# A change to a kernel

A Trainium2 kernel in Tile for eight cores. Each change is traced through the code before it is run; then its result is given, and at the end why.

## The inputs

From the reference program:

~~~python
D_MODEL = 1024
BATCH = 1
SEQ = 1024
DEPTH = 1
D_MIX = D_MODEL
D_LRU = D_MIX // 2
LRU_BLOCKS = 8
LRU_BLOCK = D_LRU // LRU_BLOCKS
LRU_C = 8.0
CONV_W = 4
CONV_LEFT = 2
N_ATT_HEADS = 4
D_ATT = D_MIX - D_LRU
HEAD_DV = D_ATT // N_ATT_HEADS
HEAD_DK = HEAD_DV // 2
QK_W = N_ATT_HEADS * 2 * HEAD_DK
D_IN_PROJ = 2 * D_LRU + 2 * QK_W + D_ATT
SPLITS = [D_LRU, 2 * D_LRU, 2 * D_LRU + QK_W, 2 * D_LRU + 2 * QK_W]
N_BUCKETS = 32
MAX_DISTANCE = 128
Q_BLOCK = 128
N_EXPERTS = 16
EC_FACTOR = 2
D_FF_EXPERT = D_MODEL
EPS = 1e-6
kernel_name = 'hybrid_rglru_diffattn_ecmoe_block'
_drawn_inputs = setup_float32
def setup_float32(seed: int = 0) -> dict:
    key = jax.random.key(0)
    ks = jax.random.split(key, 26)
    f32 = jnp.float32
    def nrm(k, shape, fan_in):
        return jax.random.normal(k, shape, f32) * (fan_in ** -0.5)
    def gain(k, shape):
        return 1.0 + 0.02 * jax.random.normal(k, shape, f32)
    a0 = jax.random.uniform(ks[12], (DEPTH, 2, D_LRU), f32, minval=0.9, maxval=0.999)
    return {
        'x': jax.random.normal(ks[0], (BATCH, SEQ, D_MODEL), f32),
        'c': jax.random.normal(ks[1], (BATCH, D_MODEL), f32),
        'w_mod': nrm(ks[2], (DEPTH, D_MODEL, 6 * D_MODEL), D_MODEL),
        'b_mod': 0.02 * jax.random.normal(ks[3], (DEPTH, 6 * D_MODEL), f32),
        'g_norm1': gain(ks[4], (DEPTH, D_MODEL)),
        'w_in': nrm(ks[5], (DEPTH, D_MODEL, D_IN_PROJ), D_MODEL),
        'conv_w': nrm(ks[6], (DEPTH, CONV_W, 1, D_LRU), CONV_W),
        'conv_b': 0.02 * jax.random.normal(ks[7], (DEPTH, D_LRU), f32),
        'lru_w_a': nrm(ks[8], (DEPTH, 2, LRU_BLOCKS, LRU_BLOCK, LRU_BLOCK), LRU_BLOCK),
        'lru_b_a': 0.1 * jax.random.normal(ks[9], (DEPTH, 2, D_LRU), f32),
        'lru_w_x': nrm(ks[10], (DEPTH, 2, LRU_BLOCKS, LRU_BLOCK, LRU_BLOCK), LRU_BLOCK),
        'lru_b_x': 0.1 * jax.random.normal(ks[11], (DEPTH, 2, D_LRU), f32),
        'lru_lambda': jnp.log(a0) - jnp.log1p(-a0),
        'g_q': gain(ks[13], (DEPTH, HEAD_DK)),
        'g_k': gain(ks[14], (DEPTH, HEAD_DK)),
        'lambda_qk': 0.1 * jax.random.normal(ks[15], (DEPTH, 4, HEAD_DK), f32),
        'g_attn_out': gain(ks[16], (DEPTH, HEAD_DV)),
        'rel_bias': 0.5 * jax.random.normal(ks[17], (N_BUCKETS, N_ATT_HEADS), f32),
        'w_out': nrm(ks[18], (DEPTH, D_MIX, D_MODEL), D_MIX),
        'g_norm2': gain(ks[19], (DEPTH, D_MODEL)),
        'w_router': nrm(ks[20], (DEPTH, D_MODEL, N_EXPERTS), D_MODEL),
        'w1': nrm(ks[21], (DEPTH, N_EXPERTS, D_MODEL, D_FF_EXPERT), D_MODEL),
        'w3': nrm(ks[22], (DEPTH, N_EXPERTS, D_MODEL, D_FF_EXPERT), D_MODEL),
        'w2': nrm(ks[23], (DEPTH, N_EXPERTS, D_FF_EXPERT, D_MODEL), D_FF_EXPERT),
    }
def setup_float32(seed=0):
    import zlib
    import numpy as np
    out = dict(_drawn_inputs(seed))
    spreads = {}
    factors = {'g_norm1': 2.941,
     'lru_b_a': 3.843,
     'g_q': 8.0,
     'g_k': 8.0,
     'lambda_qk': 5.942,
     'g_attn_out': 8.0,
     'rel_bias': 5.747,
     'g_norm2': 4.684}
    for name, (base, spread) in spreads.items():
        noise = np.random.default_rng([zlib.crc32(name.encode()), seed]).standard_normal(out[name].shape)
        drawn = base * np.exp(spread * noise) if base else spread * noise
        out[name] = jnp.asarray(drawn.astype(out[name].dtype))
    for name, factor in factors.items():
        out[name] = (out[name] * factor).astype(out[name].dtype)
    return out
def setup_inputs():
    return {k: jnp.asarray(v).astype(jnp.bfloat16) for k, v in setup_float32(0).items()}
~~~

## The kernel

This version passes the check below. Parts that the changes do not touch are left out, as marked.

~~~python
import math
import numpy as np
import concourse.bass as bass
import concourse.tile as tile
from concourse import mybir
from concourse.libnrt import PhysicalAddress
from concourse.replica_groups import get_dma_mask_from_physical, logical_to_physical_core_id
F32 = mybir.dt.float32
BF = mybir.dt.bfloat16
F16 = mybir.dt.float16
FR = mybir.dt.float32r
ALU = mybir.AluOpType
ACTF = mybir.ActivationFunctionType
AX = mybir.AxisListType
G8 = [list(range(8))]
A2A = "R p S f -> S p R f"
AG = "R p f -> S p R f"
EPS = 1e-6
THRESH = [0, 1, 2, 3, 4, 5, 6, 7, 8, 12, 16, 23, 32, 46, 64, 91]
SW = 2048
ACTJ = (3, 4, 5, 6)
GRID = float(2**23)
# ... lines 23 to 40 left out
def _bucket_onehot():
    oh = np.zeros((32, SW), np.float32)
    for i in range(SW):
        rel = i - 1023
        n = abs(rel)
        b = sum(1 for t in THRESH[1:] if n >= t)
        oh[b + (16 if rel > 0 else 0), i] = 1.0
    return oh
def kernel(tc: tile.TileContext, ins: dict, outs: list) -> None:
    nc = tc.nc
    V, S, T, PL, SP = nc.vector, nc.scalar, nc.tensor, nc.gpsimd, nc.sync
# ... lines 52 to 70 left out
    trid = nc.inline_tensor(np.tile(trih, (1, 4)).astype(bf), name="c_tri")
# ... lines 72 to 78 left out
    iotad = nc.inline_tensor(np.tile(np.arange(1024, dtype=np.float16), (128, 1)), name="c_iota")
# ... lines 80 to 84 left out
    def stream():
        cnt[0] += 1
        return f"s{cnt[0]}"
    with tc.tile_pool(name="sb", bufs=1) as pool, tc.tile_pool(
        name="ps", bufs=1, space=bass.MemoryType.PSUM
    ) as pp, tc.tile_pool(name="dr", bufs=1, space=bass.MemoryType.DRAM) as dp:
        live = []
        DEF = {"P": (0, 8), "A": (0, 1), "B": (2, 4), "C": (1, 3), "C3": (3, 3), "A2": (5, 8), "C2": (5, 8)}
        LIFE = {
# ... lines 94 to 111 left out
            **{f"fin{h}": (8, 8) for h in range(4)}, "Y0": (6, 8), "Y1": (6, 8), **{f"OB{h}": (6.7, 8) for h in range(4)},
            "CW": (0, 2), "xl0": (5, 5), "xl1": (5, 5), "xh0": (5, 5), "xh1": (5, 5), "sqx0": (5, 5), "sqx1": (5, 5), "sqx2": (5, 5), "sqx3": (5, 5), "yaT0": (4, 4), "yaT1": (4, 4), "yan0": (4, 4), "yan1": (4, 4), "on0": (4, 4), "on1": (4, 4), "od0": (4, 4), "od1": (4, 4), "wmod": (0, 0), "xo": (0, 0), "xr": (0, 0), "hT32a": (0, 0), "hT32b": (0, 0), **{f"ot{t}": (8, 8) for t in range(8)}, "WA": (0, 2), "WX": (0, 2), "xm0": (4, 6), "xm1": (4, 6), "xm2": (4, 6), "xm3": (4, 6), "oht": (0, 1),
        }
        def mk(region, name, shape, dt, parts=128):
            n = 1
            for d in shape:
                n *= d
            size = (n * mybir.dt.size(dt) + 31) // 32 * 32
            a, b = LIFE.get(name, DEF.get(region))
            off = 0
            for o, e in sorted((o, e) for o, e, x, y in live if x <= b and a <= y):
                if off + size <= o:
                    break
                off = max(off, e)
            assert off + size <= 207 * 1024, (name, off + size)
            live.append((off, off + size, a, b))
            return pool.tile([parts, *shape], dt, name=name, offset=off)
        pc = [0]
        def ps2(shape, dt=F32, parts=128):
            pc[0] += 1
            return pp.tile([parts, *shape], dt, name=f"pb{pc[0]}", tag="b2", bufs=2)
        def ps1(shape, dt=F32, parts=128):
            pc[0] += 1
            return pp.tile([parts, *shape], dt, name=f"pa{pc[0]}", tag="b1", bufs=4)
        def spin(n, alloc=None):
            d = (alloc or ps1)([512])
            for _ in range(n):
                T.matmul(d[:], pkb[:, 0, :], pkb[:].rearrange("p a b -> p (a b)"), start=True, stop=True)
        def a2a(dst, src, pattern=A2A, kind="rearrange"):
            with tc.collective(replica_groups=G8, shared_outs=[dst], sems=1, stream=stream()) as cc:
                inc = cc.remote_dma_broadcast_einops(dst, src, remote_sem=cc.sems[0], **{kind: pattern})
                cc.wait_inc(cc.sems[0], inc, acquire=[dst])
        def ag(dst, src):
            a2a(dst, src, AG, "repeat")
# ... lines 146 to 168 left out
        WA = mk("P", "WA", [128], BF)
        WX = mk("P", "WX", [128], BF)
# ... lines 171 to 180 left out
        def load_wi(c, h, trig=None):
            if trig is not None:
                PL.tensor_copy(Wi[c][h][:, 0, 0:1], trig)
            SP.dma_start(Wi[c][h][:], win[:, 4 * h : 4 * h + 4, c * 512 : (c + 1) * 512])
        oht = mk("C", "oht", [SW], BF, parts=32)
# ... lines 186 to 189 left out
        identh = mk("P", "identh", [128], F16)
        gat = mk("P", "gat", [128], BF)
        gn2 = mk("P", "gn2", [8], BF)
        wrt = mk("P", "wrt", [8, 16], BF)
# ... lines 194 to 197 left out
        for e in range(2):
            for nm in ("w1", "w3", "w2"):
                for i in range(4):
                    LIFE[f"{nm}_{e}_{i}"] = (3 if len(worder) < 7 else 4 if len(worder) < 14 else 6, 7 if e else 6.5)
                    worder.append((nm, e, i))
        def fetch(n, trig):
            for _ in range(n):
                nm, e, i = worder.pop(0)
                t = mk("P", f"{nm}_{e}_{i}", [2, 1024], BF)
                PL.tensor_copy(t[:, 0, 0:1], trig)
                SP.dma_start(t[:], ins[nm][0, e].rearrange("(k p) n -> p k n", p=128)[:, 2 * i : 2 * i + 2, :])
                wpiece[nm, e, i] = t
# ... lines 210 to 212 left out
        V.memset(onesb[:], 1.0)
        mh = mk("P", "mh", [8], F32)
        V.memset(mh[:], -0.5)
        c16 = mk("P", "c16", [1], F32)
        V.memset(c16[:], 1.0 / 16)
# ... lines 218 to 222 left out
        cf = mk("P", "cf", [8], F32)
        S.activation(cf[:], cT[:], ACTF.Tanh, scale=0.5)
        V.scalar_tensor_tensor(cf[:], cf[:], 1.0, cT[:], ALU.add, ALU.mult)
        V.tensor_scalar(cf[:], cf[:], 0.5, None, ALU.mult)
        chl = mk("P", "chl", [8, 2], BF)
        V.tensor_copy(chl[:, :, 0], cf[:])
        V.tensor_tensor(chl[:, :, 1], cf[:], chl[:, :, 0], ALU.subtract)
        lam_init = 0.8 - 0.6 * math.exp(-0.3 * 0)
        e1 = mk("P", "e1", [1], F32)
        e2 = mk("P", "e2", [1], F32)
# ... lines 233 to 236 left out
        def lambdas():
            V.tensor_tensor(lp[:], lqk[:, 0:4:2, :], lqk[:, 1:4:2, :], ALU.mult)
            V.tensor_reduce(ls[:], lp[:], AX.X, ALU.add)
            S.activation(ls[:], ls[:], ACTF.Exp)
            S.activation(e1[:], lmt[:], ACTF.Abs)
            S.activation(e1[:], e1[:], ACTF.Exp, scale=-1.0)
            S.activation(e1[:], e1[:], ACTF.Ln, bias=1.0)
            V.tensor_scalar(e2[:], lmt[:], 0.0, None, ALU.min)
            V.tensor_tensor(nlam[:], ls[:, 1:2], ls[:, 0:1], ALU.subtract)
            V.tensor_scalar(nlam[:], nlam[:], -lam_init, None, ALU.add)
            V.tensor_tensor(e2[:], e2[:], e1[:], ALU.subtract)
            V.tensor_scalar(Lh[:], e2[:], 4.0, None, ALU.mult)
        psm = ps1([6, 2])
        for k in range(8):
            for j in range(6):
                T.matmul(
                    psm[:, j, :], wmod[:, k, j * 128 : (j + 1) * 128], chl[:, k, :],
                    start=(k == 0 and j == 0), stop=(k == 7), skip_group_check=True,
                )
        xr = mk("A", "xr", [1024], F32)
        ss1 = mk("P", "ss1", [1], F32)
        S.activation(xr[:], xo[:], ACTF.Square, accum_out=ss1[:])
        V.tensor_scalar(ss1[:], ss1[:], 1.0 / 1024, EPS, ALU.mult, ALU.add)
        r1 = mk("P", "r1", [1], F32)
        PL.tensor_tensor(r1[:], ss1[:], mh[:, 0:1], ALU.pow)
        for hf in range(2):
            sl = slice(64 * hf, 64 * hf + 64)
            PL.tensor_copy(cwt[sl, 0:1], r1[sl])
            PL.dma_start(cwt[sl, :], ins["conv_w"][0, :, 0, :].rearrange("w c -> c w"))
            PL.dma_start(cbt[sl, :], ins["conv_b"][0, :].unsqueeze(1))
            PL.dma_start(WA[sl, :].rearrange("c (r d) -> c r d", r=2), ins["lru_w_a"][0, :, 0].rearrange("r c d -> c r d"))
            PL.dma_start(WX[sl, :].rearrange("c (r d) -> c r d", r=2), ins["lru_w_x"][0, :, 0].rearrange("r c d -> c r d"))
        V.tensor_scalar(xr[:], xo[:], r1[:], None, ALU.mult)
        mown = mk("P", "mown", [6], F32)
# ... lines 271 to 288 left out
        for hf in range(2):
            psr.append(ps2([1024]))
            for q in range(2):
                T.matmul(psr[hf][:, q * 512 : q * 512 + 512], rbf[:], oht[:, hf * 1024 + q * 512 : hf * 1024 + q * 512 + 512], start=True, stop=True)
        gqk = mk("P", "gqk", [64], F32)
        V.tensor_tensor(gqk[:], gqt[:], gkt[:], ALU.mult)
# ... lines 295 to 299 left out
        CW = mk("P", "CW", [4, 128], BF)
        cwf = mk("P", "cwf", [4], F32)
        V.tensor_copy(cwf[:], cwt[:])
        cbf = mk("P", "cbf", [1], F32)
        V.tensor_copy(cbf[:], cbt[:])
        mfl = mall[:].rearrange("p r j -> p (r j)")
        sh1, sc1, g1, sh2, sc2, g2 = (mfl[:, 8 * i : 8 * i + 8] for i in range(6))
# ... lines 307 to 309 left out
        for h in range(2):
            h32.append(mk("A", "hT32a" if h == 0 else "hT32b", [4, 128], F32))
            hTh.append(mk("A", f"hTh{h}", [4, 128], BF))
            hTl.append(mk("A", f"hTl{h}", [4, 128], BF))
            for k in range(4):
                kk = 4 * h + k
                if h:
                    S.activation(h32[h][:, k, :], psx[h][:, k, :], ACTF.Identity, bias=sh1[:, kk : kk + 1], scale=A1[:, kk : kk + 1])
                else:
                    V.tensor_scalar(h32[h][:, k, :], psx[h][:, k, :], A1[:, kk : kk + 1], sh1[:, kk : kk + 1], ALU.mult, ALU.add)
        S.copy(hTh[1][:], h32[1][:])
        S.copy(xT[:], pst[:])
        V.tensor_copy(hTh[0][:], h32[0][:])
        V.tensor_tensor(hTl[0][:], h32[0][:], hTh[0][:], ALU.subtract)
        V.tensor_tensor(hTl[1][:], h32[1][:], hTh[1][:], ALU.subtract)
        for w in range(4):
            V.tensor_scalar(CW[:, w, :], m64t, cwf[:, w : w + 1], None, ALU.mult)
        load_wi(2, 0, hTh[0][:, 0, 0:1])
        load_wi(2, 1, hTh[0][:, 0, 0:1])
        nat = [mk("C", f"nat{i}", [8, 128], BF) for i in range(3)]
        tr = [mk("C", f"tr{i}", [8, 128], BF) for i in range(3)]
        qf = mk("C", "qf", [8, 64], F32)
        sq5 = mk("C", "sq5", [8, 64], F32)
        ssq = mk("C", "ssq", [8], F32)
        Zr = mk("C", "Zr", [8, 128], BF)
        Qr = mk("C", "Qr", [8, 128], BF)
        K1 = mk("C", "K1", [8, 128], BF)
        K2 = mk("C", "K2", [8, 128], BF)
        Vn = mk("C", "Vn", [8, 128], F16)
        Vr = mk("C", "Vr", [8, 128], F16)
        pj = {}
        steps = [(h, part, k) for h in range(2) for part in (hTh, hTl) for k in range(4)]
        def proj(c, half, n0=0, n1=8):
            if half == 0:
                pj[c] = ps1([512])
            for n in range(8 * half + n0, 8 * half + n1):
                h, part, k = steps[n]
                T.matmul(pj[c][:], part[h][:, k, :], Wi[c][h][:, k, :], start=(n == 0), stop=(n == 15))
        def flip(src, dst, copy=S.copy):
            ps = ps1([8, 128], BF)
            for u in range(8):
                T.transpose(ps[:, u, :], src[:, u, :], identb)
            copy(dst, ps[:])
        def hilo(ps, dst):
            pv = ps[:].rearrange("p (u c) -> p u c", u=8)
            S.copy(dst[:, :, 0:64], pv)
            V.tensor_tensor(dst[:, :, 64:128], pv, dst[:, :, 0:64], ALU.subtract)
        def qkstat(ps):
            S.activation(sq5[:], ps[:].rearrange("p (u c) -> p u c", u=8), ACTF.Square)
            V.tensor_reduce(ssq[:], sq5[:], AX.X, ALU.add)
            V.tensor_scalar(ssq[:], ssq[:], 1.0 / 64, EPS, ALU.mult, ALU.add)
            PL.tensor_tensor(ssq[:], ssq[:], mh[:], ALU.pow)
        def qkscale(ps):
            V.tensor_tensor(qf[:], ps[:].rearrange("p (u c) -> p u c", u=8), ssq[:].unsqueeze(2).broadcast_to([128, 8, 64]), ALU.mult)
        def load_wo2(h, trig):
            t = WO2[h][0]
            PL.tensor_copy(t[:, 0, 0:1], trig)
            for hf in range(2):
                SP.dma_start(t[64 * hf : 64 * hf + 64, :, :], wo[256 * h : 256 * h + 256].rearrange("(n c) d -> c n d", c=64))
        sel = mk("P", "sel", [16, 128], BF, parts=48)
        iot = mk("P", "iot", [1024], F16)
        aux = mk("P", "aux", [8, 6], BF)
        trit = mk("P", "trit", [4, 128], BF)
        cwc = mk("P", "cwc", [2, 8], F32)
        gao = mk("P", "gao", [128], F32)
        def gated(t, src, trig, first=None):
            PL.tensor_copy(t[:, 0:1] if first is None else first, trig)
            SP.dma_start(t, src)
        def late_loads(i, trig):
            if i < 2:
                load_wo2(i, trig)
            elif i == 2:
                gated(sel[:], seld[:], trig[0:48], sel[:, 0, 0:1])
                gated(iot[:], iotad[:], trig)
                gated(aux[:, :, 0:2], auxd[:], trig, aux[:, 0, 0:1])
                gated(trit[:].rearrange("p a b -> p (a b)"), trid[:], trig)
                gated(cwc[:], cwd[:], trig, cwc[:, 0, 0:1])
            elif i == 3:
                gated(WOa[:], wo[512:1024].rearrange("(h c) d -> c h d", c=128), trig, WOa[:, 0, 0:1])
            elif i == 4:
                gated(gat[:], ins["g_attn_out"][0].partition_broadcast(128), trig)
                gated(gn2[:], ins["g_norm2"][0].rearrange("(k p) -> p k", p=128), trig)
                gated(wrt[:], ins["w_router"][0].rearrange("(k p) e -> p k e", p=128), trig, wrt[:, 0, 0:1])
                PL.tensor_scalar(gao[:], gat[:], 1.0 - lam_init, None, ALU.mult)
        lambdas()
        proj(0, 0)
        proj(0, 1)
        hilo(pj[0], nat[0])
        S.copy(strip[:, 1024:2048], psr[1][:])
        V.tensor_copy(strip[:, 0:1024], psr[0][:])
        sdr = dp.tile([128 * SW], BF, name="sdr")
        Tb = mk("C", "Tb", [1920], BF)
        proj(3, 0)
        flip(nat[0], tr[0][:])
        a2a(XLp[:, 2:1026].rearrange("p (r f) -> p r f", r=8), tr[0][:])
        load_wi(4, 0, nat[0][:, 0, 0:1])
        SP.dma_start(sdr[:].rearrange("(p n) -> p n", n=SW), strip[:])
        load_wi(4, 1, tr[0][:, 0, 0:1])
        SP.dma_start(
            Tb[:],
            sdr[127 : 127 + 128 * (SW - 1)].rearrange("(p n) -> p n", n=SW - 1)[:, 0:1920],
        )
        proj(3, 1)
        qkstat(pj[3])
        load_wi(1, 0, ssq[:, 0:1])
        load_wi(1, 1, ssq[:, 0:1])
        SP.dma_start(identh[:], idnh[:])
        proj(2, 0)
        psc = ps2([1024])
        for q in range(2):
            for w in range(4):
                T.matmul(psc[:, q * 512 : q * 512 + 512], CW[:, w, :], XLp[:, q * 512 + w : q * 512 + w + 512], start=(w == 0), stop=(w == 3))
        proj(2, 1)
        qkscale(pj[3])
        V.tensor_tensor(qf[:], qf[:], gqk[:].unsqueeze(1).broadcast_to([128, 8, 64]), ALU.mult)
        for i in range(2):
            V.tensor_copy(nat[0][:, :, 64 * i : 64 * i + 64], qf[:])
        V.tensor_tensor(nat[1][:, :, 0:64], qf[:], nat[0][:, :, 0:64], ALU.subtract)
        V.tensor_copy(nat[1][:, :, 64:128], nat[1][:, :, 0:64])
        xc = mk("B", "xc", [1024], F32)
        xcs = mk("B", "xcs", [1024], BF)
        S.activation(xcs[:], psc[:], ACTF.Identity, bias=cbf[:])
        late_loads(2, xcs[:, 0:1])
        V.tensor_scalar(xc[:], psc[:], cbf[:], None, ALU.add)
        qkstat(pj[2])
        V.tensor_tensor(xcs[64:128, :], xc[64:128, :], xcs[64:128, :], ALU.subtract)
        flip(nat[0], tr[0][:])
        a2a(K1[:], tr[0][:])
        flip(nat[1], tr[1][:])
        a2a(K2[:], tr[1][:])
        proj(4, 0)
        psa = ps2([1024])
        psi = ps2([1024])
        for q in range(2):
            sl = slice(q * 512, q * 512 + 512)
            T.matmul(psa[:, sl], WA[:], xcs[:, sl], start=True, stop=True)
        for q in range(2):
            sl = slice(q * 512, q * 512 + 512)
            T.matmul(psi[:, sl], WX[:], xcs[:, sl], start=True, stop=True)
        at = mk("B", "at", [1024], F32)
        ut = mk("B", "ut", [1024], F32)
        sqt = mk("B", "sqt", [1024], F32)
        gz = mk("B", "gz", [512], F32)
        gt = mk("B", "gt", [512], F32)
        S.activation(at[:], psa[:], ACTF.Tanh, bias=bah[:], scale=0.5)
        S.activation(at[:], at[:], ACTF.Exp, bias=Lh[:], scale=Lh[:])
        S.activation(sqt[:], at[:], ACTF.Square)
        S.activation(ut[:], psi[:], ACTF.Tanh, bias=bxh[:], scale=0.5)
        proj(4, 1, 0, 4)
        qkscale(pj[2])
        V.tensor_copy(nat[2][:, :, 0:64], qf[:])
        V.tensor_tensor(nat[2][:, :, 64:128], qf[:], nat[2][:, :, 0:64], ALU.subtract)
        flip(nat[2], tr[2][:], V.tensor_copy)
        a2a(Qr[:], tr[2][:])
        proj(4, 1, 4, 8)
        V.tensor_scalar(sqt[:], sqt[:], 1.0, None, ALU.min)
        S.activation(sqt[:], sqt[:], ACTF.Sqrt, bias=c16[:], scale=-1.0 / 16)
        V.tensor_copy(Vn[:, 0:8:2, :], pj[4][:].rearrange("p (h d) -> p h d", h=4))
        PL.tensor_copy(Vn[:, 1:8:2, :], Vn[:, 0:8:2, :])
        a2a(Vr[:], Vn[:])
        V.scalar_tensor_tensor(ut[:], ut[:], 1.0, xc[:], ALU.add, ALU.mult)
        proj(1, 0)
        hs = mk("B", "hs", [1024], F32)
        yl = mk("B", "yl", [512], F32)
        YS = mk("B", "YS", [8, 128], BF)
        YSf = YS[:].rearrange("p r f -> p (r f)")
        halves = [(slice(512 * q, 512 * q + 512), slice(64 * q, 64 * q + 64)) for q in range(2)]
        def lru_tail(i):
            if i == 0:
                hilo(pj[1], nat[1])
            elif i == 1:
                flip(nat[1], tr[1][:], V.tensor_copy)
                a2a(Zr[:], tr[1][:])
            elif i == 2:
                V.tensor_tensor_scan(hs[0:64, :], at[0:64, :], ut[0:64, :], 0.0, ALU.mult, ALU.add)
            elif i == 3:
                psz = ps1([512])
                Zf = Zr[:].rearrange("p r f -> p (r f)")
                for q in range(2):
                    T.matmul(psz[:], pkb[:, 2 + q, :], Zf[:, q * 512 : q * 512 + 512], start=(q == 0), stop=(q == 1))
                V.tensor_copy(gz[:], psz[:])
                PL.tensor_tensor(gt[:], gz[:], gz[:], ALU.mult)
                PL.tensor_scalar(gt[:], gt[:], 0.044715, 1.0, ALU.mult, ALU.add)
                PL.tensor_tensor(gt[:], gt[:], gz[:], ALU.mult)
            elif i == 4:
                V.tensor_tensor_scan(hs[64:128, ::-1], at[64:128, ::-1], ut[64:128, ::-1], 0.0, ALU.mult, ALU.add)
                S.activation(gt[:], gt[:], ACTF.Tanh, scale=math.sqrt(2 / math.pi))
                PL.tensor_scalar(gt[:], gt[:], 1.0, None, ALU.add)
                PL.tensor_tensor(gz[:], gt[:], gz[:], ALU.mult)
            elif i == 5:
                for qs, rows in halves:
                    V.tensor_tensor(yl[rows], hs[0:64, qs], hs[64:128, qs], ALU.add)
                V.tensor_tensor(yl[:], yl[:], gz[:], ALU.mult)
            elif i == 6:
                for qs, rows in halves:
                    S.copy(YSf[0:64, qs], yl[rows])
                for qs, rows in halves:
                    V.tensor_tensor(YSf[64:128, qs], yl[rows], YSf[0:64, qs], ALU.subtract)
                a2a(YL[:], YS[:])
        YL = mk("B", "YL", [8, 128], BF)
        Qf = Qr[:].rearrange("p r f -> p (r f)")
        K1f = K1[:].rearrange("p r f -> p (r f)")
        K2f = K2[:].rearrange("p r f -> p (r f)")
        sS = [mk("C3", f"sS{i}", [1024], F32) for i in range(2)]
        pS = [mk("C3", f"pS{i}", [8, 128], F16) for i in range(2)]
        pT = [mk("C", f"pT{i}", [8, 128], F16) for i in range(2)]
        st = [mk("C", f"st{i}", [4], F32) for i in range(8)]
        oS = mk("C", "oS", [8, 128], F32)
        def score(qt):
            b = qt % 2
            pss = ps2([1024])
            for q in range(2):
                sl = slice(q * 512, q * 512 + 512)
                T.matmul(pss[:, sl], Qf[:, qt * 128 : (qt + 1) * 128], K1f[:, sl], start=True, stop=False)
                T.matmul(pss[:, sl], Qf[:, qt * 128 : (qt + 1) * 128], K2f[:, sl], start=False, stop=True)
            y0 = 896 - 128 * qt
            V.tensor_tensor_reduce(sS[b][:], pss[:], Tb[:, y0 : y0 + 1024], 1.0, -3.0e38, ALU.add, ALU.max, st[qt][:, 0:1])
            V.tensor_scalar(st[qt][:, 1:2], st[qt][:, 0:1], -1.0, None, ALU.mult)
        def expo(qt):
            b = qt % 2
            S.activation(pS[b][:].rearrange("p r f -> p (r f)"), sS[b][:], ACTF.Exp, bias=st[qt][:, 1:2], accum_out=st[qt][:, 2:3])
        def consts1():
            A2 = mk("P", "A2", [8], F32)
            V.scalar_tensor_tensor(A2[:], sc2, 1.0, gn2[:], ALU.add, ALU.mult)
            V.tensor_scalar(A2[:], A2[:], 32.0, None, ALU.mult)
            wrA = mk("P", "wrA", [8, 16], F32)
            V.tensor_tensor(wrA[:], wrt[:], A2[:].unsqueeze(2).broadcast_to([128, 8, 16]), ALU.mult)
            sh2r = mk("P", "sh2r", [2, 8], BF)
            V.tensor_copy(sh2r[:, 0, :], sh2)
            V.tensor_tensor(sh2r[:, 1, :], sh2, sh2r[:, 0, :], ALU.subtract)
            pscb = ps2([16])
            for k in range(8):
                for i in range(2):
                    T.matmul(pscb[:], sh2r[:, i, k : k + 1].broadcast_to([128, 128]), wrt[:, k, :], start=(k == 0 and i == 0), stop=(k == 7 and i == 1))
            cB = mk("P", "cB", [16], F32)
            V.tensor_copy(cB[:], pscb[:])
            g2c = mk("P", "g2c", [8], F32)
            V.tensor_copy(g2c[:], g2)
            return A2, wrA, cB, g2c
        def consts2():
            g2r = mk("C2", "g2r", [1024], F32)
            for hf in range(2):
                psg2 = ps1([4, 128])
                for q in range(4):
                    k = hf * 4 + q
                    T.matmul(psg2[:, q, :], g2c[:, k : k + 1].broadcast_to([128, 128]), identf[:], start=True, stop=True)
                S.copy(g2r[:, hf * 512 : hf * 512 + 512], psg2[:].rearrange("p a b -> p (a b)"))
            return g2r
        def spread(qt):
            psp = ps1([8, 128], F16)
            for r in range(8):
                T.transpose(psp[:, r, :], pS[qt % 2][:, r, :], identh[:])
            return psp
        def gather_v(qt):
            pso = ps1([128])
            for r in range(8):
                T.matmul(pso[:], pT[qt % 2][:, r, :], Vr[:, r, :], start=(r == 0), stop=(r == 7))
            return pso
        score(0)
        expo(0)
        score(1)
        PL.tensor_tensor(ut[:], ut[:], sqt[:], ALU.mult)
        expo(1)
        proj(1, 1, 0, 4)
        for qt in range(9):
            if qt < 6:
                score(qt + 2)
            if qt < 8:
                psp = spread(qt)
            if qt == 0:
                proj(1, 1, 4, 8)
            if qt:
                pso = gather_v(qt - 1)
            if qt < 8:
                if qt < 6:
                    S.copy(pT[qt % 2][:], psp[:])
                else:
                    V.tensor_copy(pT[qt % 2][:], psp[:])
                V.reciprocal(st[qt][:, 3:4], st[qt][:, 2:3])
                lru_tail(qt)
            if qt:
                S.mul(oS[:, qt - 1, :], pso[:], st[qt - 1][:, 3:4])
            if qt < 6:
                expo(qt + 2)
            if qt < 4:
                late_loads((0, 1, 3, 4)[qt], st[qt][:, 3:4])
            if qt < 8:
                fetch((1, 1, 1, 1, 1, 0, 0, 0)[qt], st[qt][:, 3:4])
        Or = mk("C", "Or", [8, 128], F32)
        a2a(Or[:], oS[:])
        A2, wrA, cB, g2c = consts1()
        psA = [ps1([2, 128]) for _ in range(4)]
        for n in range(8):
            for d in range(8):
                T.matmul(
                    psA[d // 2][:, d % 2, :], WO2[n // 4][0][:, n % 4, d * 128 : (d + 1) * 128], YL[:, n, :],
                    start=(n == 0 and d % 2 == 0), stop=False, skip_group_check=True,
                )
        od = [mk("B", f"od{g}", [2, 128], F32) for g in range(2)]
        on = [mk("B", f"on{g}", [2, 128], F32) for g in range(2)]
        sso = [mk("P", f"sso{g}", [2], F32) for g in range(2)]
        yaH = [mk("B", f"yan{g}", [2, 128], BF) for g in range(2)]
        yaL = [mk("B", f"yaT{g}", [2, 128], BF) for g in range(2)]
        for g in range(2):
            V.scalar_tensor_tensor(od[g][:], Or[:, 4 * g + 1 : 4 * g + 4 : 2, :], nlam[:], Or[:, 4 * g : 4 * g + 4 : 2, :], ALU.mult, ALU.add)
            for h in range(2):
                V.scalar_tensor_tensor(on[g][:, h, :], od[g][:, h, :], 1.0, od[g][:, h, :], ALU.mult, ALU.mult, accum_out=sso[g][:, h : h + 1])
            V.tensor_scalar(sso[g][:], sso[g][:], 1.0 / 128, EPS, ALU.mult, ALU.add)
            PL.tensor_tensor(sso[g][:], sso[g][:], mh[:, 0:2], ALU.pow)
        for g in range(2):
            for h in range(2):
                V.scalar_tensor_tensor(on[g][:, h, :], od[g][:, h, :], sso[g][:, h : h + 1], gao[:], ALU.mult, ALU.mult)
            psy = ps2([2, 128])
            for h in range(2):
                T.transpose(psy[:, h, :], on[g][:, h, :], identf[:])
            S.copy(yaH[g][:], psy[:])
            if g == 0:
                yps = psy
            else:
                V.tensor_tensor(yaL[0][:], yps[:], yaH[0][:], ALU.subtract)
                V.tensor_tensor(yaL[1][:], psy[:], yaH[1][:], ALU.subtract)
        fetch(3, od[0][:, 0, 0:1])
        for g in range(2):
            for d in range(8):
                if g:
                    todo = [(yaH[1], 0), (yaH[1], 1), (yaL[1], 0), (yaL[1], 1)]
                    for part, h in todo:
                        T.matmul(
                            psA[d // 2][:, d % 2, :], WOa[:, 2 + h, d * 128 : (d + 1) * 128], part[:, h, :],
                            start=False, stop=(part is yaL[1] and h == 1), skip_group_check=True,
                        )
                else:
                    for h in range(2):
                        T.matmul(psA[d // 2][:, d % 2, :], WOa[:, h, d * 128 : (d + 1) * 128], yaH[0][:, h, :], start=False, stop=False, skip_group_check=True)
            if g == 0:
                for d in range(8):
                    for h in range(2):
                        T.matmul(psA[d // 2][:, d % 2, :], WOa[:, h, d * 128 : (d + 1) * 128], yaL[0][:, h, :], start=False, stop=False, skip_group_check=True)
            fetch(2, yaH[g][:, 0, 0:1])
        xm = [mk("P", f"xm{h}", [2, 128], F32) for h in range(4)]
# ... lines 650 to 656 left out
        for d in range(8):
            T.transpose(psn[d // 4][:, d % 4, :], xm[d // 2][:, d % 2, :], identf[:])
            T.matmul(plg[:], xm[d // 2][:, d % 2, :], wrA[:, d, :], start=(d == 0), stop=(d == 7))
            if d % 4 == 3:
                S.activation(sqx[:], psnf[d // 4], ACTF.Square, accum_out=ss2[:, d // 4 : d // 4 + 1])
        r2 = mk("P", "r2", [1], F32)
        V.scalar_tensor_tensor(r2[:], ss2[:, 0:1], 1024 * EPS, ss2[:, 1:2], ALU.add, ALU.add)
        PL.tensor_tensor(r2[:], r2[:], mh[:, 0:1], ALU.pow)
        lg = mk("P", "lg", [16], F32)
        sm = mk("P", "sm", [4], F32)
        V.scalar_tensor_tensor(lg[:], plg[:], r2[:], cB[:], ALU.mult, ALU.add)
        V.tensor_reduce(sm[:, 0:1], lg[:], AX.X, ALU.max, negate=True)
        S.activation(lg[:], lg[:], ACTF.Exp, bias=sm[:, 0:1], accum_out=sm[:, 1:2])
        V.reciprocal(sm[:, 2:3], sm[:, 1:2])
        V.tensor_scalar(lg[:], lg[:], sm[:, 2:3], GRID, ALU.mult, ALU.mult)
# ... lines 672 to 680 left out
        for h in range(2):
            S.copy(xmn[:, 4 * h : 4 * h + 4, :], psn[h][:])
        XNd = dp.tile([1024, 1024], BF, name="XNd")
        ag(XNd[:].rearrange("(r p) f -> p r f", p=128), xn[:])
# ... lines 685 to 689 left out
        def wedge(e):
            dgp[e] = ps2([8, 128])
            for q in range(2):
                T.matmul(dgp[e][:, 4 * q : 4 * q + 4, :], identb, trit[:], start=True, stop=False, skip_group_check=True)
        wedge(0)
        spin(4, ps2)
        V.tensor_copy(pr3[:, 0, :], prf)
        V.tensor_tensor(pr3[:, 1, :], prf, pr3[:, 0, :], ALU.subtract)
        V.tensor_tensor(pd[:, 0, :], prf, pr3[:, 0, :], ALU.subtract)
        V.tensor_tensor(pr3[:, 2, :], pd[:, 0, :], pr3[:, 1, :], ALU.subtract)
        pst = ps1([128], BF, parts=48)
        T.transpose(pst[:], pr3[:].rearrange("p s i -> p (s i)"), identb)
# ... lines 702 to 719 left out
        M = [[mk("C2", f"M{e}_{J}", [(7 - J) * 128], BF) for J in range(7)] for e in range(2)]
# ... lines 721 to 724 left out
        def rows(e):
            if e:
                wedge(e)
            up = ps2([8, 128])
            uq = ps1([4, 128])
            for r in range(8):
                T.matmul(up[:, r, :], sel[:, r * 2 + e, :], prT[:], start=True, stop=True)
            for r in range(4, 8):
                T.matmul(uq[:, r - 4, :], sel[:, r * 2 + e, :], prT[:], start=True, stop=True)
            for r in range(8):
                T.matmul(dgp[e][:, r, :], sel[:, r * 2 + e, :], prT[:], start=False, stop=(r % 4 == 3), skip_group_check=True)
            rp[e], rq[e] = up[:].rearrange("p r f -> p (r f)"), uq[:].rearrange("p r f -> p (r f)")
        def above(e, J):
            if J in ACTJ:
                S.activation(M[e][J][:], rq[e][:, 128 * (J - 3) :], ACTF.Sign, bias=prh[:, J, e : e + 1], scale=-1.0, accum_out=acb[:, e, J : J + 1])
            else:
                V.tensor_scalar(M[e][J][:], rp[e][:, 128 * (J + 1) :], pr[:, J, e : e + 1], None, ALU.is_le, ALU.add, accum_out=acc[:, e, J : J + 1])
        def diag(e):
            V.tensor_tensor(Md[e][:], dgp[e][:], pr[:, :, e : e + 1].broadcast_to([128, 8, 128]), ALU.is_lt)
        def count(e):
            psr = ps1([8, 1])
            for I in range(8):
                for J in range(I):
                    T.matmul(
                        psr[:, I, :], M[e][J][:, 128 * (I - J - 1) : 128 * (I - J)], (halfb if J in ACTJ else onesb)[:, 0:1],
                        start=(J == 0), stop=False,
                    )
                T.matmul(psr[:, I, :], Md[e][:, I, :], onesb[:, 0:1], start=(I == 0), stop=True)
            V.tensor_tensor(acc[:, e, :], cwc[:, 0, :], acc[:, e, :], ALU.subtract)
            V.scalar_tensor_tensor(acc[:, e, :], acb[:, e, :], -0.5, acc[:, e, :], ALU.mult, ALU.add)
            V.tensor_tensor(rk[:, e, :], acc[:, e, :], psr[:, :, 0], ALU.add)
            for r in range(8):
                (PL if r in (2, 5) else V).tensor_scalar(Sel[e][r][:], iot[:, 0:128], rk[:, e, r : r + 1], None, ALU.is_equal)
        def pick(e):
            psI = ps1([6])
            for r in range(8):
                T.matmul(psI[:], Sel[e][r][:], aux[:, r, :], start=(r == 0), stop=(r == 7))
            ic = mk("P", f"ic{e}", [6], F32)
            V.tensor_copy(ic[:], psI[:])
            V.scalar_tensor_tensor(idi[e][:], ic[:, 0:1], 128.0, ic[:, 1:2], ALU.mult, ALU.add)
            PL.indirect_dma_start(xg[e][:].rearrange("p k d -> p (k d)"), None, XNd[:], bass.IndirectOffsetOnAxis(ap=idi[e][:, 0:1], axis=0))
            V.tensor_copy(idx[:, e : e + 1], idi[e][:])
            V.tensor_tensor(gs[:, e : e + 1], ic[:, 2 + 2 * e : 3 + 2 * e], ic[:, 3 + 2 * e : 4 + 2 * e], ALU.add)
            V.tensor_scalar(gs[:, e : e + 1], gs[:, e : e + 1], 1.0 / GRID, None, ALU.mult)
        def turn(e):
            psg = [ps1([4, 128], BF) for _ in range(2)]
            for k in (0, 1, 4, 5, 2, 3, 6, 7):
                T.transpose(psg[k % 4 // 2][:, k // 4 * 2 + k % 2, :], xg[e][:, k, :], identb)
            for k in range(8):
                src, dst = psg[k % 4 // 2][:, k // 4 * 2 + k % 2, :], xe[e][k // 2][:, k % 2, :]
                if k % 4 < 2:
                    V.tensor_scalar(dst, src, A2[:, k : k + 1], sh2[:, k : k + 1], ALU.mult, ALU.add)
                else:
                    S.activation(dst, src, ACTF.Identity, bias=sh2[:, k : k + 1], scale=A2[:, k : k + 1])
        Pm = [mk("C2", f"Pm{e}", [8, 1024], BF) for e in range(2)]
        Y = [mk("A2", f"Y{e}", [8, 128], BF) for e in range(2)]
# ... lines 781 to 784 left out
        def up_proj(e, hf, q0, q1):
            if q0 == 0:
                ab[e, hf] = ps1([4, 128]), ps1([4, 128])
            for q in range(q0, q1):
                f = hf * 4 + q
                for ps, nm in zip(ab[e, hf], ("w1", "w3")):
                    for k in range(8) if q else (0, 1, 4, 5, 2, 3, 6, 7):
                        T.matmul(ps[:, q, :], wpiece[nm, e, k // 2][:, k % 2, f * 128 : (f + 1) * 128], xe[e][k // 2][:, k % 2, :], start=(k == 0), stop=(k == 7))
        def glu(e, hf):
            pa, pb = ab[e, hf]
            S.activation(th[:], pa[:], ACTF.Tanh, scale=0.5)
            V.scalar_tensor_tensor(th[:], th[:], 1.0, pa[:], ALU.add, ALU.mult)
            V.scalar_tensor_tensor(ub[e][:, hf * 4 : hf * 4 + 4, :], th[:], 0.5, pb[:], ALU.mult, ALU.mult)
        py = {}
        def down(e, f0, f1):
            for hf in range(2):
                if f0 == 0:
                    py[e, hf] = ps2([512])
                for f in range(f0, f1):
                    T.matmul(py[e, hf][:], ub[e][:, f, :], wpiece["w2", e, f // 2][:, f % 2, hf * 512 : hf * 512 + 512], start=(f == 0), stop=(f == 7))
        def weigh(e):
            for hf in range(2):
                V.scalar_tensor_tensor(
                    yb[e][:, hf * 4 : hf * 4 + 4, :].rearrange("p s f -> p (s f)"), py[e, hf][:], gs[:, e : e + 1], g2r[:, hf * 512 : hf * 512 + 512], ALU.mult, ALU.mult
                )
            a2a(Y[e][:], yb[e][:])
        def place(e, r0, r1):
            for r in range(r0, r1):
                V.tensor_scalar(Pm[e][:, r, :], iot[:], idall[:, r, e : e + 1], None, ALU.is_equal)
# ... lines 814 to 837 left out
        XR = mk("C2", "XR", [8, 128], BF)
# ... lines 839 to 858 left out
        OB = [mk("P", f"OB{h}", [2, 8, 128], BF) for h in range(4)]
        fin = [mk("P", f"fin{h}", [2, 128], BF) for h in range(4)]
        pcb = [ps1([2, 128]) for _ in range(4)]
        def merge(e, h, r):
            for t in range(2):
                tt = 2 * h + t
                T.matmul(
                    pcb[h][:, t, :], Pm[e][:, r, tt * 128 : (tt + 1) * 128], Y[e][:, r, :],
                    start=(e == 0 and r == 0 and t == 0), stop=(e == 1 and r == 7), skip_group_check=True,
                )
# ... lines 869 to 897 left out
~~~

## The check

Each version is built for the chip and then run in the instruction-level simulator with its race detector on. The run must end, and the outputs must be finite and agree with the reference within bounds. A version can fail by a data race, a semaphore race, a deadlock, NaN or inf, wrong values, a read of memory that it has not written, or a refusal by the build. The simulator fills memory that was never written with NaN and refuses most reads of bytes that still belong to an earlier tile. Tile gives a tile its slot at its first write; tiles of one tag take their slots in the order in which the code first writes them, while other ready work may be reordered; a deadlock over slots is found when the kernel is built.

## Change 1, to the kernel above

~~~diff
--- before.py
+++ after.py
@@ -386,11 +386,10 @@
                 gated(cwc[:], cwd[:], trig, cwc[:, 0, 0:1])
             elif i == 3:
                 gated(WOa[:], wo[512:1024].rearrange("(h c) d -> c h d", c=128), trig, WOa[:, 0, 0:1])
-            elif i == 4:
+            else:
                 gated(gat[:], ins["g_attn_out"][0].partition_broadcast(128), trig)
                 gated(gn2[:], ins["g_norm2"][0].rearrange("(k p) -> p k", p=128), trig)
                 gated(wrt[:], ins["w_router"][0].rearrange("(k p) e -> p k e", p=128), trig, wrt[:, 0, 0:1])
-                PL.tensor_scalar(gao[:], gat[:], 1.0 - lam_init, None, ALU.mult)
         lambdas()
         proj(0, 0)
         proj(0, 1)
@@ -411,6 +410,8 @@
         )
         proj(3, 1)
         qkstat(pj[3])
+        warm = mk("P", "warm", [1], F32)
+        S.activation(warm[:], mh[:, 0:1], ACTF.Tanh)
         load_wi(1, 0, ssq[:, 0:1])
         load_wi(1, 1, ssq[:, 0:1])
         SP.dma_start(identh[:], idnh[:])
@@ -422,30 +423,28 @@
         proj(2, 1)
         qkscale(pj[3])
         V.tensor_tensor(qf[:], qf[:], gqk[:].unsqueeze(1).broadcast_to([128, 8, 64]), ALU.mult)
-        for i in range(2):
-            V.tensor_copy(nat[0][:, :, 64 * i : 64 * i + 64], qf[:])
+        V.tensor_copy(nat[0][:, :, 0:64], qf[:])
         V.tensor_tensor(nat[1][:, :, 0:64], qf[:], nat[0][:, :, 0:64], ALU.subtract)
-        V.tensor_copy(nat[1][:, :, 64:128], nat[1][:, :, 0:64])
         xc = mk("B", "xc", [1024], F32)
         xcs = mk("B", "xcs", [1024], BF)
         S.activation(xcs[:], psc[:], ACTF.Identity, bias=cbf[:])
         late_loads(2, xcs[:, 0:1])
+        V.scalar_tensor_tensor(xcs[64:128, :], psc[64:128, :], cbf[64:128], xcs[64:128, :], ALU.add, ALU.subtract)
+        S.copy(nat[0][:, :, 64:128], qf[:])
+        S.copy(nat[1][:, :, 64:128], nat[1][:, :, 0:64])
+        qkstat(pj[2])
         V.tensor_scalar(xc[:], psc[:], cbf[:], None, ALU.add)
-        qkstat(pj[2])
-        V.tensor_tensor(xcs[64:128, :], xc[64:128, :], xcs[64:128, :], ALU.subtract)
         flip(nat[0], tr[0][:])
         a2a(K1[:], tr[0][:])
         flip(nat[1], tr[1][:])
         a2a(K2[:], tr[1][:])
-        proj(4, 0)
         psa = ps2([1024])
         psi = ps2([1024])
-        for q in range(2):
-            sl = slice(q * 512, q * 512 + 512)
-            T.matmul(psa[:, sl], WA[:], xcs[:, sl], start=True, stop=True)
-        for q in range(2):
-            sl = slice(q * 512, q * 512 + 512)
-            T.matmul(psi[:, sl], WX[:], xcs[:, sl], start=True, stop=True)
+        for ps, w in ((psa, WA), (psi, WX)):
+            for q in range(2):
+                sl = slice(q * 512, q * 512 + 512)
+                T.matmul(ps[:, sl], w[:], xcs[:, sl], start=True, stop=True)
+        proj(4, 0)
         at = mk("B", "at", [1024], F32)
         ut = mk("B", "ut", [1024], F32)
         sqt = mk("B", "sqt", [1024], F32)
@@ -455,20 +454,20 @@
         S.activation(at[:], at[:], ACTF.Exp, bias=Lh[:], scale=Lh[:])
         S.activation(sqt[:], at[:], ACTF.Square)
         S.activation(ut[:], psi[:], ACTF.Tanh, bias=bxh[:], scale=0.5)
-        proj(4, 1, 0, 4)
+        proj(4, 1, 0, 2)
         qkscale(pj[2])
         V.tensor_copy(nat[2][:, :, 0:64], qf[:])
         V.tensor_tensor(nat[2][:, :, 64:128], qf[:], nat[2][:, :, 0:64], ALU.subtract)
         flip(nat[2], tr[2][:], V.tensor_copy)
         a2a(Qr[:], tr[2][:])
-        proj(4, 1, 4, 8)
+        proj(4, 1, 2, 8)
         V.tensor_scalar(sqt[:], sqt[:], 1.0, None, ALU.min)
         S.activation(sqt[:], sqt[:], ACTF.Sqrt, bias=c16[:], scale=-1.0 / 16)
         V.tensor_copy(Vn[:, 0:8:2, :], pj[4][:].rearrange("p (h d) -> p h d", h=4))
         PL.tensor_copy(Vn[:, 1:8:2, :], Vn[:, 0:8:2, :])
         a2a(Vr[:], Vn[:])
         V.scalar_tensor_tensor(ut[:], ut[:], 1.0, xc[:], ALU.add, ALU.mult)
-        proj(1, 0)
+        proj(1, 0, 0, 6)
         hs = mk("B", "hs", [1024], F32)
         yl = mk("B", "yl", [512], F32)
         YS = mk("B", "YS", [8, 128], BF)
@@ -476,13 +475,15 @@
         halves = [(slice(512 * q, 512 * q + 512), slice(64 * q, 64 * q + 64)) for q in range(2)]
         def lru_tail(i):
             if i == 0:
+                V.tensor_tensor_scan(hs[0:64, :], at[0:64, :], ut[0:64, :], 0.0, ALU.mult, ALU.add)
+            elif i == 1:
                 hilo(pj[1], nat[1])
-            elif i == 1:
+            elif i == 2:
                 flip(nat[1], tr[1][:], V.tensor_copy)
                 a2a(Zr[:], tr[1][:])
-            elif i == 2:
-                V.tensor_tensor_scan(hs[0:64, :], at[0:64, :], ut[0:64, :], 0.0, ALU.mult, ALU.add)
             elif i == 3:
+                V.tensor_tensor_scan(hs[64:128, ::-1], at[64:128, ::-1], ut[64:128, ::-1], 0.0, ALU.mult, ALU.add)
+            elif i == 4:
                 psz = ps1([512])
                 Zf = Zr[:].rearrange("p r f -> p (r f)")
                 for q in range(2):
@@ -491,16 +492,14 @@
                 PL.tensor_tensor(gt[:], gz[:], gz[:], ALU.mult)
                 PL.tensor_scalar(gt[:], gt[:], 0.044715, 1.0, ALU.mult, ALU.add)
                 PL.tensor_tensor(gt[:], gt[:], gz[:], ALU.mult)
-            elif i == 4:
-                V.tensor_tensor_scan(hs[64:128, ::-1], at[64:128, ::-1], ut[64:128, ::-1], 0.0, ALU.mult, ALU.add)
-                S.activation(gt[:], gt[:], ACTF.Tanh, scale=math.sqrt(2 / math.pi))
-                PL.tensor_scalar(gt[:], gt[:], 1.0, None, ALU.add)
-                PL.tensor_tensor(gz[:], gt[:], gz[:], ALU.mult)
             elif i == 5:
                 for qs, rows in halves:
                     V.tensor_tensor(yl[rows], hs[0:64, qs], hs[64:128, qs], ALU.add)
+            elif i == 6:
+                S.activation(gt[:], gt[:], ACTF.Tanh, scale=math.sqrt(2 / math.pi))
+                V.scalar_tensor_tensor(gz[:], gt[:], 1.0, gz[:], ALU.add, ALU.mult)
                 V.tensor_tensor(yl[:], yl[:], gz[:], ALU.mult)
-            elif i == 6:
+            elif i == 7:
                 for qs, rows in halves:
                     S.copy(YSf[0:64, qs], yl[rows])
                 for qs, rows in halves:
@@ -529,6 +528,7 @@
             b = qt % 2
             S.activation(pS[b][:].rearrange("p r f -> p (r f)"), sS[b][:], ACTF.Exp, bias=st[qt][:, 1:2], accum_out=st[qt][:, 2:3])
         def consts1():
+            V.tensor_scalar(gao[:], gat[:], 1.0 - lam_init, None, ALU.mult)
             A2 = mk("P", "A2", [8], F32)
             V.scalar_tensor_tensor(A2[:], sc2, 1.0, gn2[:], ALU.add, ALU.mult)
             V.tensor_scalar(A2[:], A2[:], 32.0, None, ALU.mult)
@@ -570,14 +570,17 @@
         score(1)
         PL.tensor_tensor(ut[:], ut[:], sqt[:], ALU.mult)
         expo(1)
-        proj(1, 1, 0, 4)
+        late_loads(0, st[0][:, 0:1])
+        late_loads(1, st[1][:, 0:1])
+        proj(1, 0, 6, 8)
+        proj(1, 1, 0, 1)
         for qt in range(9):
             if qt < 6:
                 score(qt + 2)
             if qt < 8:
                 psp = spread(qt)
-            if qt == 0:
-                proj(1, 1, 4, 8)
+            if qt < 2:
+                proj(1, 1, 1 + 3 * qt, 4 + 4 * qt)
             if qt:
                 pso = gather_v(qt - 1)
             if qt < 8:
@@ -591,8 +594,8 @@
                 S.mul(oS[:, qt - 1, :], pso[:], st[qt - 1][:, 3:4])
             if qt < 6:
                 expo(qt + 2)
-            if qt < 4:
-                late_loads((0, 1, 3, 4)[qt], st[qt][:, 3:4])
+            if qt < 2:
+                late_loads(qt + 3, st[qt][:, 3:4])
             if qt < 8:
                 fetch((1, 1, 1, 1, 1, 0, 0, 0)[qt], st[qt][:, 3:4])
         Or = mk("C", "Or", [8, 128], F32)
~~~

### Trace

1. Hunks in order.
 - `late_loads`: the last branch becomes `else`, and the `gao` scaling on the Pool engine goes.
 - New `warm` tile, 32 bytes, and a Tanh of `mh[:, 0:1]`.
 - `nat[0]`, `nat[1]`, `xcs`, `xc`: copies move to ScalarE, and the low half of `xcs` reads `psc` directly.
 - `psa`/`psi` matmuls (tag b2) come before `proj(4, 0)` (tag b1).
 - `proj(4, 1)` splits at 2; `proj(1, 0)` is cut to `proj(1, 0, 0, 6)`.
 - `lru_tail` is renumbered over 0 to 7: `hs`, `nat[1]`, `Zr`, `gz`, `gt`, `yl`, `YS`.
 - `consts1` writes `gao` on VectorE.
 - After `expo(1)`: `late_loads(0)`, `late_loads(1)`, `proj(1, 0, 6, 8)`, `proj(1, 1, 0, 1)`; the loop issues the rest of `proj(1, 1)` and late loads 3 and 4.

2. `late_loads`. Calls are now with i = 2 (after `xcs`), 0 and 1 (before the loop), and `qt + 3` = 3, 4 for qt = 0, 1. Each load is still issued once; `else` is met only with 4. Triggers: `st[0][:, 0:1]` and `st[1][:, 0:1]` are written by `score(0)` and `score(1)`, both printed above the calls, and `st[qt][:, 3:4]` by `V.reciprocal` earlier in the same trip. `gat` is loaded in trip 1, and `consts1()` runs after the loop. Is `gao` written before its reader? `on[g]` reads `gao[:]` after the `A2, wrA, cB, g2c = consts1()` line, so yes. The places given to `WO2` are in left-out lines; nothing is concluded about them.

3. `warm` reads `mh[:, 0:1]`, filled by `V.memset(mh[:], -0.5)`. Its result has no reader. Tanh of -0.5 is finite. This closes.

4. The `nat`/`xcs` hunk. `nat[0]` columns 0:64 come from VectorE and 64:128 from `S.copy(nat[0][:, :, 64:128], qf[:])`, both of the same `qf`. Both precede `flip(nat[0], ...)`. `nat[1]` columns 64:128 copy columns 0:64, already written by the subtract. The new instruction `V.scalar_tensor_tensor(xcs[64:128, :], psc[64:128, :], cbf[64:128], xcs[64:128, :], ALU.add, ALU.subtract)` computes psc + cbf - bf16 part, the same value as before. Is its PSUM operand legal? The Trainium skill's PSUM page allows a VectorE instruction one tensor input from PSUM, and here only `psc` is there. All operands start at partition 64 and the output is elementwise in place. `xc` is still written before `V.scalar_tensor_tensor(ut...)` reads it. `late_loads(2, xcs[:, 0:1])` reads before the overwrite and Tile orders that pair.
 Does `qkstat(pj[2])` overwrite `ssq` too early? `qkscale(pj[3])` is above it, so the earlier value has been consumed.

5. `psa`/`psi`. b2 order is psc, psa, psi, with two slots; psi needs psc's slot, released after the `xc` read, which waits on nothing of psi. Each 512-column half is one bank with start and stop both True. `proj(4, 0)` afterwards is on b1, so b2 does not depend on it. No cycle.

6. `proj(4, 1, 0, 2)` then `proj(4, 1, 2, 8)`: half = 1, so n runs 8, 9, then 10 to 15; n == 15 stops. `pj[4]` was made in `proj(4, 0)` and is not remade, since the tile is made only `if half == 0:`.

7. `proj(1, ...)` by hand. Body: `if half == 0: pj[c] = ps1([512])`, then `for n in range(8 * half + n0, 8 * half + n1)` with `start=(n == 0)`.
 - `proj(1, 0, 0, 6)`: half 0, makes tile A, n = 0 to 5, n = 0 starts.
 - `proj(1, 0, 6, 8)`: half is again 0. Does the guard look at n0? It does not. A second `ps1([512])`, tile B, replaces `pj[1]`, and n = 6, 7 go into tile B with start False.
 - `proj(1, 1, 0, 1)`: n = 8 into B. Trip 0: `proj(1, 1, 1, 4)`, n = 9 to 11. Trip 1: `proj(1, 1, 4, 8)`, n = 12 to 15, stop at 15.
 Ranges cover 0 to 15, but over two tiles. `hilo(pj[1], nat[1])` at i == 1 reads B only. Tile A is never read.

8. What tile B holds. No matmul into B has start True. By the Trainium skill's PSUM page, a matmul without first_mm adds where the written bit is set and overwrites where it is clear, and the bits belong to physical PSUM, as earlier users left them. B's slot comes from the four b1 slots. The recent b1 tiles in order are pj0, pj3, flip of Z's `nat[0]`, pj2, flip K1, flip K2, pj4, flip Q, A, then B. Pool fullness at B: A's accesses end at n = 5 and it is free after them, so B need not wait; which slot it is given is left open here.
 - After pj4 or A, every one of the 512 columns has its bit set, so n = 6 reads bytes left by an earlier tile and adds to them.
 - After a bf16 flip, the same page says the transpose clears the bank's bits and was not seen to set them on its outputs; n = 6 then overwrites, and the sum lacks n = 0 to 5.
 Nothing between the flip and B writes B's bank with a start. So B either takes in another tile's data or loses 6 of 16 terms: the four high parts of the first half and two low parts. The lost terms feed the gate `gz`, then `yl`, and all outputs.

9. Could the slots deadlock? A is released after n = 5; B lives until `hilo` in trip 1. In trips 0 and 1 the b1 tiles are psp0, psp1, pso0, beside B: four. psp0 is released by its `pT` copy. No wait needs a later tile.

10. `lru_tail` renumbering. i = 0 scans `ut`, after `PL.tensor_tensor(ut[:], ut[:], sqt[:], ALU.mult)`. i = 1 fills `nat[1]`, after n = 15 issued earlier in trip 1. i = 2 flips and exchanges into `Zr`; i = 4 reads `Zr`. i = 3 scans rows 64:128; i = 5 adds both. i = 6 does Tanh and `V.scalar_tensor_tensor(gz[:], gt[:], 1.0, gz[:], ...)`, equal to the former two Pool steps. i = 7 fills `YS` and sends; the call sits under `if qt < 8`, so it runs at trip 7. `YL` is read after the loop. These stages close.

11. Weighing. The only fault is the second tile in `proj(1, 0, 6, 8)`, certain in the code. A simulator that follows written bits and refuses bytes of an earlier tile meets it at n = 6, where an accumulation without a start lands on a bank whose contents belong to another tile. If the slot's bits happen to be clear, the result on a chip is instead a finite but wrong gate. The forecast is a failure, first as a read of another tile's data, with wrong values second.

Verdict before the run: it reads memory that it has not written, or goes out of bounds (chance of passing: 3 in 100).

### Result

The version read memory that it had not written, or went out of bounds.

~~~text
concourse.bass_interp.WorkerFailure: Worker process crashed during simulation: 1 (exit code 1), 2 (exit code 1), 3 (exit code 1), 4 (exit code 1), 5 (exit code 1), 6 (exit code 1), 8 (exit code 1)
Worker 1 raised RuntimeError: Attempt to read data for psum tensor pa21_626 (id: 21) accessed memory that's potentially conflicting with
- pa10_436 (line 135, id: 10)
(The other workers' errors are in this exception's `raised`, and on stderr.)
~~~

## Trying a fix

Steps 7 and 8 found it: `proj(1, 0, 6, 8)` makes a second accumulator. `pa21` is likely that tile and `pa10` likely `pj[2]`, an earlier user of its bytes; left-out `ps1` calls prevent an exact count. The unstarted n = 6 product reads them.

~~~diff
--- before.py
+++ after.py
@@ -341,5 +341,5 @@
         steps = [(h, part, k) for h in range(2) for part in (hTh, hTl) for k in range(4)]
         def proj(c, half, n0=0, n1=8):
-            if half == 0:
+            if half == 0 and n0 == 0:
                 pj[c] = ps1([512])
             for n in range(8 * half + n0, 8 * half + n1):
~~~

Only `proj(1, 0, 0, 6)` now makes `pj[1]`; n = 0 to 15 add into it, and `hilo` reads it in trip 1. It lives longer, but with psp0, psp1 and pso0 it fills exactly four b1 slots. The remaining risk is placement: `late_loads(0)`, `late_loads(1)` and the first `fetch` now precede the last reads of `Wi[1]`, whose lifetime is in left-out lines. That weighs moderately against a pass. Chance of passing: 82 in 100.

The patched version passed the check.

The run confirms that a single accumulator for `pj[1]` closes the fault; the patched version was not run on a chip. The patch cures and gives up nothing, since all five pieces of `proj(1, ...)` keep their places. The placement risk, a guess at left-out lines, did not show. The message names no instruction, but the n = 6 product is the first to touch that tile. No other printed `proj` split needs mending.

## Why change 1 failed

The Trainium skill's PSUM page decides it: a matmul without first_mm adds where the written bit is set and overwrites where it is clear. The refusal over an earlier tile's bytes is the check's own rule.

A chip's result would be wrong too (not run): n = 0 to 5 are lost, and bits left set add the old projection. Before the change, `proj(1, 0)` was one call, which protected the bare guard.

The trace in hindsight. Step 8 has two slips, and neither changes the verdict. It calls the first flip's source "Z's `nat[0]`", but that tile holds `pj[0]` and goes to `XLp`; Z comes from `pj[1]` by way of `nat[1]`. Its "either takes in another tile's data or loses 6 of 16 terms" is too narrow, since the six terms are lost in both branches unless B's slot was A's. If B's slot was `pj[2]`'s, as the try holds likely, its bits were set and the adding branch applies. Step 7 decided the case and holds. Step 2 left `WO2` unplaced on left-out lines. The patched version passed with the moved copies, the direct `psc` operand, the early late loads and the renumbered `lru_tail` all in place, in simulation and together; no run tested one of them alone.

To carry over. When a change splits one call of an accumulating helper into several, check that the tile is made only on the piece that issues the start matmul, by running the helper's guard with each new argument.
